# A change to a kernel

A Trainium2 kernel in raw Bass. Each change is traced through the code before it is run; then its result is given, and at the end why.

## The inputs

From the reference program:

~~~python
D_MODEL = 1024
BATCH = 1
SEQ = 256
DEPTH = 2
HEAD_DIM = 64
N_SB = 6
N_DSA = 6
N_IDX = 8
IDX_DIM = 64
TOPK_MAX = 256
N_HG = 4
HG_DK = 128
HG_DV = 64
D_FF = 4 * D_MODEL
ROPE_THETA = 500000.0
ROT_DIM = HEAD_DIM // 4
Q_BLOCK = 128
HG_CHUNK = 64
EPS = 1e-6
F_MIN = 1e-12
NEG = -1e30
W_SB = N_SB * HEAD_DIM
W_DSA = N_DSA * HEAD_DIM
W_HF = N_HG * HG_DK
W_HV = N_HG * HG_DV
IDX_SCALE = (IDX_DIM * N_IDX) ** -0.5
SPLITS = (W_SB, W_SB, W_SB,
          W_DSA, HEAD_DIM, HEAD_DIM,
          N_IDX * IDX_DIM, IDX_DIM, N_IDX,
          W_HF, W_HF, W_HV, W_HV,
          D_MODEL, D_MODEL, D_MODEL)
D_IN = sum(SPLITS)
DEPTH_2 = 1
MEM_LEN = 256
GRID_W = 64
NA_HEADS = D_MODEL // (2 * HEAD_DIM)
NA_WIN_ROWS = 8
NA_WIN_COLS = 16
DIL_PAIRS = ((128, 1), (512, 4), (2048, 16))
DIL_GROUPS = len(DIL_PAIRS)
DIL_HEADS_PER_GROUP = D_MODEL // (4 * HEAD_DIM)
DIL_HEADS = DIL_GROUPS * DIL_HEADS_PER_GROUP
DIL_BLOCK = 128
MEM_HEADS = 4
T5_BUCKETS = 32
T5_MAX_DIST = 1024
def setup_inputs(seed=0):
    out = dict(first_inputs(seed))
    for name, value in second_inputs(seed + 1).items():
        if name != "x":
            out[name + "_2"] = value
    return out
def setup_inputs(seed=0):
    import zlib
    import numpy as np
    out = dict(_drawn_inputs(seed))
    spreads = {}
    factors = {'norm_mix': 3.234,
     'qn_dsa': 5.829,
     'kn_dsa': 6.961,
     'hgrn_lb': 3.562,
     'hgrn_onorm': 4.469,
     'g_mix_2': 8.0,
     'qk_gain_2': 4.251,
     't5_table_2': 4.041,
     'g_mem_2': 8.0,
     'b_r1_2': 64.0,
     'b_r2_2': 34.768,
     'na_rpb_2': 4.558,
     'g_ffn_2': 8.0}
    for name, (base, spread) in spreads.items():
        noise = np.random.default_rng([zlib.crc32(name.encode()), seed]).standard_normal(out[name].shape)
        drawn = base * np.exp(spread * noise) if base else spread * noise
        out[name] = jnp.asarray(drawn.astype(out[name].dtype))
    for name, factor in factors.items():
        out[name] = (out[name] * factor).astype(out[name].dtype)
    return out
~~~

## The kernel

This version passes the check below. Parts that the changes do not touch are left out, as marked.

~~~python
import math
from contextlib import ExitStack
import numpy as np
import concourse.bass as bass
from concourse import mybir
F32 = mybir.dt.float32
U32 = mybir.dt.uint32
ALU = mybir.AluOpType
ACT = mybir.ActivationFunctionType
AX = mybir.AxisListType
P = 128
T = 256
NT = T // P
D = 1024
KD = D // P
DEPTH = 2
HD = 64
# ... lines 18 to 20 left out
N_SB, N_DSA, N_IDX, N_HG, HG_DV, HG_CHUNK = 6, 6, 8, 4, 64, 64
# ... lines 22 to 33 left out
D_FF = 4 * D
# ... lines 35 to 45 left out
MSLOTS = 12
# ... lines 47 to 53 left out
PT_NEEDS = (5, 5, 6, 6, 2, 2, 2, 3, 3, 3, 4, 1)
DIL_UNITS, NA_UNITS = 4, 12
PT_GAIN = (0, 0, 1, 1, 2, 2, 2, 3, 3, 3, 4, 5)
# ... lines 57 to 63 stand in the diff
    c = [(n, "w_mem_kv_2", 0, 0, w) if n == "kv" else (n, "w_in", 0, COL[{"d": "dq", "si": "sv"}.get(n, n)], w)
         for n, w, _ in projections(l)]
    c += [(("g", j), "w_in", 0, COL["gsb"] + 512 * j, 512) for j in range(6)]
# ... lines 67 to 78 left out
        for kind, v in (("dl", u), ("dn", u - 1), ("dt", u - 2), ("dp", u - 3)):
# ... lines 80 to 83 left out
GATE_ORDER = ("m1", "m2", "m5", "m6", "m7", "m3", "m4")
def block2_steps():
# ... lines 86 to 107 left out
    for u in range(6, 19):
        four = unit(u)
# ... lines 110 to 125 left out
ROW_PLACE = {"m1": ("ty0", 0), "m5": ("ty0", 1), "m2": ("tx0", 0), "m6": ("tx0", 1), "m3": ("tx1", 0), "m7": ("tx1", 1),
             "m4": ("ty1", 0)}
ROW_STARTS = {"m1": "ty0", "m2": "tx0", "m7": "tx1", "m4": "ty1"}
ROW_ENDS = {"m5": "ty0", "m6": "tx0", "m3": "tx1", "m4": "ty1"}
WO_ORDER = (("m1", "m5", "m2", "m6", "m7", "m3", "m4"), GATE_ORDER)
# ... lines 131 to 137 stand in the diff
    def g(n=1):
# ... lines 139 to 152 stand in the diff
    att = attn_steps(N_DSA // 2 * NT)
    at = 0
    for j in range(LEVELS):
        n = 3 if j < 4 else 2
        s.append(("lm", j))
# ... lines 158 to 171 left out
class Banks:
# ... lines 173 to 177 left out
    def give(self, key, long=False, told=True):
        if long:
            b = RING + self.long_turn % 2
            self.long_turn += 1
        else:
            b = self.turn % self.ring
            self.turn += 1
        self.give_at(key, b, told)
    def give_at(self, key, b, told=True):
        assert key not in self.at, key
# ... lines 188 to 193 left out
        b, _, f = self.at[key]
        return self.full_sem[b], f + 1
    def freed(self, key):
        b, u, _ = self.at[key]
        return self.free_sem[b], u + 1
    def before(self, key):
        b, u, _ = self.at[key]
        return self.free_sem[b], u
def build(nc, a, out):
    ctx = ExitStack()
    with ctx:
# ... lines 205 to 207 left out
        def sem(name):
            return ctx.enter_context(nc.semaphore(name))
        CW = a["c_main"].shape[1]
# ... lines 211 to 214 left out
        hT = sb("hT", [P, KD, T])
        small = sb("small", [P, 512])
        REGION = 27712
        region = sb("region", [P, REGION + CW])
        cst = region[:, REGION:REGION + CW]
        class Cutter:
            def __init__(self, tile, end, at=0):
                self.tile, self.end, self.at = tile, end, at
            def cut(self, *dims):
                n = math.prod(dims)
                v = self.tile[:, self.at:self.at + n]
                self.at += n
                assert self.at <= self.end, self.at
                if len(dims) == 2:
                    v = v.rearrange("p (a b) -> p a b", a=dims[0])
                elif len(dims) == 3:
                    v = v.rearrange("p (a b c) -> p a b c", a=dims[0], b=dims[1])
                return v
# ... lines 233 to 271 left out
        A = Cutter(region, REGION)
        sqT, skT, sv = A.cut(3, T), A.cut(3, T), A.cut(NT, 384)
# ... lines 274 to 284 left out
        hqT = A.cut(N_HG, T)
        at_f = A.at
        fT = A.cut(N_HG, T)
# ... lines 288 to 292 left out
        sbL = A.cut(N_SB, 384)
# ... lines 294 to 301 left out
        at_hsg = A.at
        hsg = [Cutter(region, REGION, at_hsg + 256 * j).cut(T) for j in range(2)]
        A.at += 768
        gT = A.cut(24, T)
# ... lines 306 to 316 left out
        M = Cutter(region, REGION)
        hid = M.cut(NF, T)
        at_corners = M.at
        corners = [M.cut(8, P) for _ in range(2)]
# ... lines 321 to 342 left out
        own_flat = own_slot[:, :, :].rearrange("p k n -> p (k n)")
# ... lines 344 to 349 left out
        def prb2(u):
            if u % 3 == 0:
                return (own_flat if u < DIL_UNITS else hT_flat)[:, 0:1536]
            return xn2_flat[:, 0:1536] if u % 3 == 1 else PP[:, 0, 1536:3072]
        own_quarters = own_flat.rearrange("p (j k n) -> p j k n", j=4, k=4)
        low_quarters = Cutter(region, REGION).cut(2, 4, 256)
# ... lines 356 to 363 stand in the diff
        p_corners = Cutter(region, slot_at(7), slot_at(6) + 2048).cut(8, 256)
        def oT2(c):
# ... lines 366 to 381 left out
        eight = fine[3][:, :, 0:8]
# ... lines 383 to 406 left out
        bank_full = [sem(f"bank{b}_full") for b in range(8)]
        bank_free = [sem(f"bank{b}_free") for b in range(8)]
        slot_full = [sem(f"slot{j}_full") for j in range(MSLOTS)]
        (x_late_loaded, first_half_loaded, down_chunk_used, consts_loaded, x_loaded, first_loaded, eps_set, act_step, dve_step, ss_ready, ffn_squared, ffn_summed,
         rs_ready, diag_ready, log1p_ready, exp_z_ready, sp_ready, sba_ready, head_sums, head_std, R_ready, sig_ready, f_ready,
         logf_ready, level_exponents, level_exps, level_ready, o_sums, o_std, og_ready, rel_used, rowmax_ready,
         exps_ready, probs_ready, probsT_used, gates_ready, mix_ready, hid_ready, lb_shifted, lb_exps,
         mem_loaded, kv_stored, kv_loaded, dense_turned, dense_hT, t5_loaded, t5_masked, t5_stored, t5_copied, bias_loaded, seg_squared, seg_sums, seg_std, seg_normed,
# ... lines 415 to 421 stand in the diff
             "exps_ready probs_ready probsT_used gates_ready mix_ready hid_ready lb_shifted lb_exps "
             "mem_loaded kv_stored kv_loaded dense_turned dense_hT t5_loaded t5_masked t5_stored t5_copied bias_loaded seg_squared seg_sums seg_std seg_normed "
             "router_shifted router_exps gates_made gateT_ready gate_stored aT_ready sig2_ready "
# ... lines 425 to 431 stand in the diff
        chunk_at = {c[0]: n for n, c in enumerate(chunks)}
        arrive, slot_total = [], [0] * MSLOTS
        for n, c in enumerate(chunks):
            slot_total[n % SLOTS] += 16 * len(COLUMNS.get(c[0][1], ())) or 16 * {"w_br": 3, "w_down": 2}.get(c[2], 1)
            arrive.append((slot_full[n % SLOTS], slot_total[n % SLOTS]))
# ... lines 437 to 441 left out
        def slot(n):
            return ring[:, n % SLOTS, :, :]
        def by_expert(q, g):
            return q > 0 and not (q == QUADS - 1 and g > 0)
        bk = Banks(bank_full, bank_free)
        last_use = [None] * NCH
        def used(chunk, key):
            last_use[chunk_at[chunk]] = bk.full(key)
# ... lines 450 to 457 stand in the diff
            bk.give((l, "d", 0))
            give_turns(l, "hT", 1)
            bk.give((l, "d", 1))
            used((l, "d"), (l, "d", 1))
            for n, _, w in projections(l)[1:-4]:
# ... lines 463 to 467 left out
                if n in ("iq", "hi"):
# ... lines 469 to 472 left out
                    for part in (("iq",) if n == "iq" else ("hi", "hg")):
                        used((l, part), (l, "ty1", fam))
                elif n != "hg":
                    for m in range(w):
# ... lines 477 to 495 stand in the diff
                elif s[0] == "z":
                    for h in (2 * s[1], 2 * s[1] + 1):
                        bk.give((l, "z", h))
# ... lines 499 to 672 left out
        N_MIX, N_MEM, N_MLP, N_P, N_FFN = (0, 3), 1, (2, 4), 5, 6
        ACT_TURNS = {n: (0, 1) if n in (N_MIX[1], N_P) else (0, 2) for n in range(N_FFN)}
        def hid_done(l, tile):
            return hid_ready, 16 * l + 2 * (tile // 4 + 1)
        def up_weights(l, c):
# ... lines 678 to 689 stand in the diff
                w = slot(chunk_at[(l, "iq")])
                return [[w[:, 4 * kh:4 * kh + 4, 256 * fh:256 * fh + 256] for kh in range(2)] for fh in range(2)]
            return [[slot(chunk_at[(l, n)])[:, 4 * kh:4 * kh + 4, 0:256] for kh in range(2)] for n in ("hi", "hg")]
        def row_weight_sums(l, c):
            a21 = row_weights(l, c)[1][0]
# ... lines 695 to 700 left out
        def p_weight_sums_at(c):
            a21 = p_weights(c)[1][0]
            three = (own_flat[:, 0:1024], aux_flat[:, 1024:2048], own_flat[:, 3072:4096]) if c == 5 else \
                (PP[:, 0, 0:1024], PP[:, 1, 0:1024], aux_flat[:, 0:1024])
            s1, s2, s4 = [v.rearrange("p (k n) -> p k n", k=4) for v in three]
# ... lines 706 to 713 left out
        def wo_weight_sums(l, n):
            a21 = wo_weights(l, n)[1][0]
# ... lines 716 to 728 left out
        def load_chunk(queue, m):
# ... lines 730 to 732 left out
            if j != HALVES:
                flat = wslot[j].rearrange("p k n -> p (k n)")
                dst = flat.rearrange("p (e f) -> p e f", e=4)
            g, piece = c // 4, c % 4
            if by_expert(q, g):
                rows = a[("w1_2", "w3_2", "w2_2")[g]][0, 4 * q + piece].rearrange("(p k) n -> p (k n)", p=P)
                if j != HALVES:
                    queue.dma_start(flat, rows).then_inc(exp_arrive[m][0], 16)
                    return
                src = rows.rearrange("p (e f) -> p e f", e=4)
            elif g < 2 and q == 0:
                w = a[("w1_2", "w3_2")[g]][0, es].rearrange("e (c k p) n -> p c e k n", p=P, c=4)
                dst = dst.rearrange("p e (k n) -> p e k n", k=2)
                for e in range(4):
                    queue.dma_start(dst[:, e], w[:, piece, e]).then_inc(exp_arrive[m][0], 16)
# ... lines 748 to 766 left out
        def load_expert(queue, q, ex):
            src = a[("w1_2", "w3_2", "w2_2")[q % 3]][0, bass.ds(ex, 1), :, :].rearrange("e (k p) n -> p (e k) n", p=P)
            dst = wslot[q]
            if q % 3 == 2:
                dst = dst.rearrange("p k n -> p (k n)").rearrange("p (k n) -> p k n", k=4)
# ... lines 772 to 886 left out
        def _(pe):
# ... lines 888 to 894 left out
            def arrived(chunk):
                n = chunk_at[chunk]
                pe.wait_ge(*arrive[n])
                return slot(n)
            def wait_freed(keys):
                last = {}
                for k in keys:
                    s, v = bk.freed(k)
                    last[bk.bank(k)] = max(v, last.get(bk.bank(k), 0))
                for b in sorted(last):
                    pe.wait_ge(bank_free[b], last[b])
# ... lines 906 to 919 left out
            def feature_major(key, w, act, halves=(0, 1)):
                b = bank_of(key) if 0 in halves else psum[bk.bank(key)]
                for k in range(4 * halves[0], 4 * halves[-1] + 4):
                    t = mm(b[:, 0:T], w[:, k, :], act[:, k, :], start=(k == 0), stop=(k == KD - 1))
                if 1 in halves:
                    full(t, key)
# ... lines 926 to 998 left out
            def row_products(l, c):
                (a11, a12), (a21, a22) = row_weights(l, c)
                (b11, b12), (b21, b22) = raw_quarters()
                s1, s2, s3, s4 = row_weight_sums(l, c)
                r1, r2, r3, r4 = [gate_rows_sums[0][:, j] for j in range(4)]
                for part in (("iq",) if c == "iq" else ("hi", "hg")):
                    arrived((l, part))
                for n, m in enumerate(GATE_ORDER):
# ... lines 1007 to 1010 left out
                    if 2 <= n < 6:
                        pe.wait_ge(row_quarter_sums, 8 * l + 4 * ROW_SEVENS.index(c) + n - 1)
# ... lines 1013 to 1020 left out
            def p_product(c, m):
                (a11, a12), (a21, a22) = p_weights(c)
                (b11, b12), (b21, b22) = h_quarters()
                s1, s2, s3, s4 = p_weight_sums_at(c)
                r1, r2, r3, r4 = [p_row_sums_at[:, j] for j in range(4)]
# ... lines 1026 to 1032 left out
                if 2 <= n < 6:
                    pe.wait_ge(p_quarter_sums, 4 * P_SEVENS.index(c) + n - 1)
# ... lines 1035 to 1042 left out
            def wo_product(l, n, m):
                (a11, a12), (a21, a22) = wo_weights(l, n)
                (b11, b12), (b21, b22) = mix_quarters()
                s1, s2, s3, s4 = wo_weight_sums(l, n)
                r1, r2, r3, r4 = [wo_row_sums_at[:, j] for j in range(4)]
# ... lines 1048 to 1062 left out
                if m in ROW_ENDS:
                    full(t, (l, ROW_ENDS[m], "wo", n))
            def gate_product(l, c, t2, m):
# ... lines 1066 to 1083 stand in the diff
                b = psum[bk.bank((l, {"ux": "gx", "uy": "gy"}[name], c, t2))][:, P * place:P * place + P]
                for k in range(4):
                    t = mm(b, left[:, k, P * t2:P * t2 + P], right[:, k, :], start=(k == 0), stop=(k == 3))
# ... lines 1087 to 1089 left out
            for l in range(DEPTH):
# ... lines 1091 to 1115 left out
                for s in MIX:
# ... lines 1117 to 1123 left out
                    elif kind == "rt":
                        pe.wait_ge(R_ready, l + 1)
                        b, c = bank_of(key), s[1]
                        for i in range(NT):
# ... lines 1128 to 1138 stand in the diff
                            for g in range(DIL_G):
                                b = bank_of((2, "t5", g))
                                t = mm(b[0:4, :], t5_tab[:, 4 * g:4 * g + 4], t5_onehot[:, 512 * g:512 * g + 512],
# ... lines 1142 to 1149 stand in the diff
                        for hh, r in enumerate(rows):
                            t = mm(b[hh][:, T:T + P], skT[r, c, P:T], sqT[r, c, P:T], start=False, stop=True)
# ... lines 1152 to 1175 left out
                    elif kind == "ix":
                        i, j = s[1], s[2]
                        if i == 0 and j == 0:
                            wait_freed([(l, "rt", c) for c in range(9)])
# ... lines 1180 to 1189 left out
                    elif kind == "hl" and s[1] < LAST:
                        j = s[1]
                        half = HG_CHUNK >> (j - 1)
# ... lines 1193 to 1210 left out
                    elif kind == "ho":
                        pe.wait_ge(rows_copied, 2 * l + 2)
                        wait_freed([(l, "hj"), (l, "hx"), (l, "hl", LAST, 0), (l, "hl", LAST, 1)])
# ... lines 1214 to 1554 left out
        def _(act):
            A_ = nc.scalar.activation
            steps = [0]
            def link(ins):
                ins.then_inc(act_step, 1)
                steps[0] += 1
                act.wait_ge(act_step, steps[0])
            def read(key):
                act.wait_ge(*bk.full(key))
                return psum[bk.bank(key)]
            def free(ins, key):
                ins.then_inc(bank_free[bk.bank(key)], 1)
# ... lines 1567 to 1584 left out
            def seg_square(j):
# ... lines 1586 to 1599 left out
                dst = (squares if j else mem_squares)[:, 0:NT * w].rearrange("p (i f) -> p i f", i=NT)
                A_(dst, src, ACT.Square).then_inc(seg_squared, 1)
            def seg_sqrt(j):
                nh = segments[j][2]
                act.wait_ge(seg_sums, j + 1)
                A_(seg_sd[:, :, 0:nh], seg_ss[:, :, 0:nh], ACT.Sqrt, bias=eps_c, scale=1.0 / HD).then_inc(seg_std, 1)
            def attention(at, kind, u):
                segs, i, _ = at.duos[u]
                U, w = at.first + u, P * at.tiles(u) * len(at.duos[u][0])
                if kind == "dl":
                    if len(at.parts(u)) > 1:
                        act.wait_ge(rowmax_ready, at.in_parts(u))
                    for hh in range(2):
                        if len(at.parts(u)) == 1:
                            act.wait_ge(*bk.freed((at.tag, "dl", u, 0, hh)))
# ... lines 1615 to 1629 left out
            def row_m1(l, c):
                A_(row_corners[:, 6, :], read((l, "ty0", c))[:, 0:256], ACT.Copy).then_inc(row_m1_copied, 1)
                act.wait_ge(*bk.freed((l, "ty1", c)))
                return row_corners[:, 0:4, :].rearrange("p (f i) n -> p f i n", f=2)
            act.wait_ge(eps_set, 1)
            for l in range(DEPTH):
# ... lines 1636 to 1644 left out
                A_(sd14, ss14, ACT.Sqrt, bias=eps_c, scale=1.0 / HD).then_inc(head_std, 1)
                four = row_m1(l, "iq")
# ... lines 1647 to 1655 left out
                four = row_m1(l, "hh")
# ... lines 1657 to 1659 left out
                for i in range(NT):
                    A_(hsg[i], four[:, 1, i, :], ACT.Sigmoid, scale=r_[i]).then_inc(sig_ready, 1)
# ... lines 1662 to 1671 left out
                for s in MIX:
                    kind, key = s[0], (l,) + s
                    if kind == "g":
                        if l == 0 and s[1] == 0:
# ... lines 1676 to 1686 stand in the diff
                    elif kind == "gs":
                        n = 24 - LATE_GATES
# ... lines 1689 to 1705 stand in the diff
                        free(A_(RT[:, s[1], :], read(key)[:, 0:T], ACT.Copy), key)
                    elif kind == "z":
                        for h in (2 * s[1], 2 * s[1] + 1):
                            t = A_(sbL[:, h, :], read((l, "z", h))[:, 0:384], ACT.Abs)
                        link(t)
                        two = sbL[:, 2 * s[1]:2 * s[1] + 2, :]
                        A_(two, two, ACT.Exp, scale=-1.0).then_inc(exp_z_ready, 1)
                    elif kind == "ln":
# ... lines 1714 to 1718 left out
                        A_(fT, fT, ACT.Ln).then_inc(logf_ready, 1)
                    elif kind == "u":
                        two = sbL[:, 2 * s[1]:2 * s[1] + 2, :]
                        for h in (2 * s[1], 2 * s[1] + 1):
                            act.wait_ge(*bk.freed((l, "u", h)))
# ... lines 1724 to 1744 left out
                    elif kind == "on":
                        act.wait_ge(o_sums, l + 1)
                        A_(sd8, ss8, ACT.Sqrt, bias=eps_c, scale=1.0 / HD).then_inc(o_std, 1)
# ... lines 1748 to 1751 left out
                for n in range(2):
                    if n:
                        act.wait_ge(wo_added, 2 * l + 1)
                    A_(row_corners[:, 6, :], read((l, "ty0", "wo", n))[:, 0:256], ACT.Copy).then_inc(wo_m1_copied, 1)
                norm(N_MLP[l])
                tiles = hid.rearrange("p (c f t) n -> p c t f n", f=2, t=2)
                for n in range(16):
                    c, t2 = n // 2, n % 2
                    A_(corners[t2][:, 6, :], read((l, "uy", c, t2))[:, 0:P], ACT.Copy).then_inc(m1_copied, 1)
                    act.wait_ge(*bk.freed((l, "uy", c, t2)))
                    four = corners[t2][:, 0:4, :]
                    link(A_(four, four, ACT.Relu))
                    A_(tiles[:, c, t2], four.rearrange("p (f i) t -> p f (i t)", f=2), ACT.Square).then_inc(hid_ready, 1)
# ... lines 1765 to 1771 left out
            for st in B2:
                if st[0] == "p" and st[3] == 1 and P_ORDER.index(st[1]) % 2 == 0:
                    projected(st[1], st[2])
                elif st[0] == "pk":
# ... lines 1776 to 1778 left out
                    four = p_corners[:, 0:4, :].rearrange("p (f i) n -> p f i n", f=2)
# ... lines 1780 to 1846 left out
        def _(dve):
            V = nc.vector
            steps = [0]
            def link(ins):
                ins.then_inc(dve_step, 1)
                steps[0] += 1
                dve.wait_ge(dve_step, steps[0])
            def read(key):
                dve.wait_ge(*bk.full(key))
                return psum[bk.bank(key)]
            def free(ins, key):
                ins.then_inc(bank_free[bk.bank(key)], 1)
            def own(key):
                dve.wait_ge(*bk.freed(key))
            def bc(ap, dims):
                return ap.broadcast_to([P] + dims)
# ... lines 1863 to 2032 left out
            def p_row_quarter_sums():
# ... lines 2034 to 2036 left out
                r1, r2, r3, r4 = [p_row_sums_at[:, j] for j in range(4)]
# ... lines 2038 to 2041 left out
            def p_weight_sums(c):
                dve.wait_ge(*arrive[chunk_at[(2, ("p", c))]])
                (a11, a12), (a21, a22) = p_weights(c)
                s1, s2, s3, s4 = p_weight_sums_at(c)
# ... lines 2046 to 2051 left out
                V.tensor_tensor(s4, a12, s2, ALU.subtract).then_inc(p_quarter_sums, 1)
            def p_corner_sums(c):
# ... lines 2054 to 2057 left out
                eight = p_corners.rearrange("p (a b) n -> p a b n", a=2)
                pairs = p_corners.rearrange("p (a b) n -> p a b n", b=2)
# ... lines 2060 to 2068 left out
            def wo_sums(l, m):
                (b11, b12), (b21, b22) = mix_quarters()
                r1, r2, r3, r4 = [wo_row_sums_at[:, j] for j in range(4)]
                if m in (1, 2, 4, 5):
                    if m == 1:
                        dve.wait_ge(*arrive[chunk_at[(l, ("wo", 0))]])
                    (a11, a12), (a21, a22) = wo_weights(l, 0)
                    s1, s2, s3, s4 = wo_weight_sums(l, 0)
# ... lines 2077 to 2083 left out
                elif m == 3:
                    dve.wait_ge(mix_ready, KD * l + 4)
                    V.tensor_tensor(r1, b12, b11, ALU.subtract).then_inc(wo_row_sums, 1)
                elif m == 7:
                    dve.wait_ge(mix_ready, KD * l + 8)
                    dve.wait_ge(wo_row_sums, 4 * l + 1)
                    V.tensor_tensor(r2, b22, r1, ALU.subtract).then_inc(wo_row_sums, 1)
                    V.tensor_tensor(r3, b22, b12, ALU.subtract).then_inc(wo_row_sums, 1)
                    dve.wait_ge(wo_row_sums, 4 * l + 2)
                    V.tensor_tensor(r4, r2, b21, ALU.subtract).then_inc(wo_row_sums, 1)
            def second_wo_sums(l):
                dve.wait_ge(*arrive[chunk_at[(l, ("wo", 1))]])
                (a11, a12), (a21, a22) = wo_weights(l, 1)
                s1, s2, s3, s4 = wo_weight_sums(l, 1)
                V.tensor_tensor(s1, a21, a22, ALU.add).then_inc(wo_quarter_sums, 1)
                dve.wait_ge(wo_quarter_sums, 8 * l + 5)
                V.tensor_tensor(s2, s1, a11, ALU.subtract).then_inc(wo_quarter_sums, 1)
                V.tensor_tensor(s3, a11, a21, ALU.subtract).then_inc(wo_quarter_sums, 1)
                dve.wait_ge(wo_quarter_sums, 8 * l + 6)
                V.tensor_tensor(s4, a12, s2, ALU.subtract).then_inc(wo_quarter_sums, 1)
            def wo_corner_sums(l, n):
                dve.wait_ge(wo_m1_copied, 2 * l + n + 1)
                eight = row_corners.rearrange("p (a b) n -> p a b n", a=2)
                pairs = row_corners.rearrange("p (a b) n -> p a b n", b=2)
# ... lines 2108 to 2118 left out
                four = row_corners[:, 0:4, :].rearrange("p (f i) n -> p f i n", f=2)
                for i in range(NT):
# ... lines 2121 to 2137 stand in the diff
                link(V.tensor_tensor(r1, b12, b11, ALU.subtract))
                link(V.tensor_tensor(r2, b22, r1, ALU.subtract))
# ... lines 2140 to 2160 stand in the diff
                dve.wait_ge(*hid_done(l, 17 + 2 * c4))
                if c4 >= 2:
                    dve.wait_ge(down_chunk_used, 7 * l + c4 - 1)
                (a11, a12), (a21, a22) = down_rows(c4)
# ... lines 2165 to 2175 left out
                V.tensor_tensor(asum[:, 4], a12, a22, ALU.subtract).then_inc(sums_ready, 1)
# ... lines 2177 to 2189 left out
            for l in range(DEPTH):
# ... lines 2191 to 2196 left out
                for i in range(NT):
                    dve.wait_ge(*bk.freed((l, "d", i)))
# ... lines 2199 to 2226 left out
                for k in (0, 4):
                    t = V.tensor_tensor(hT[:, k:k + 4, :], hR[:, k:k + 4, :], bc(rsb, [4, T]), ALU.mult)
                free(t, (l, "rsb"))
                own((l, "rsb"))
                gate_weight_sums(l, "hf")
# ... lines 2232 to 2241 stand in the diff
                    seg_norm(0)
                for s in MIX:
# ... lines 2244 to 2252 stand in the diff
                            free(V.tensor_tensor(t5_rows[:, cs], read(key)[0:4, :], t5_rows[:, cs], ALU.add), key)
                            own(key)
                            V.tensor_copy(t5_rows[:, cs], t5_rows[:, cs]).then_inc(t5_masked, 1)
                    elif kind == "ln":
                        for c in range(3):
# ... lines 2258 to 2265 left out
                            V.tensor_tensor(two, two, bc(sbmask.unsqueeze(1), [2, 384]), ALU.mult).then_inc(sp_ready, 1)
# ... lines 2267 to 2269 left out
                    elif kind == "hp":
                        for m in range(N_HG):
                            if m < 2:
                                dve.wait_ge(seven_sigmoids, 6 * l + m + 1)
# ... lines 2274 to 2277 left out
                        V.tensor_scalar(fT, fT, F_MIN, None, ALU.max).then_inc(f_ready, 1)
# ... lines 2279 to 2286 left out
                    elif kind == "ix":
                        i, j = s[1], s[2]
                        n = l * 16 + 8 * i + j
                        dve.wait_ge(*bk.freed(key))
# ... lines 2291 to 2310 left out
                    elif kind == "lv":
                        j, e = s[1], E[s[1] % 2]
                        if j < 2:
                            dve.wait_ge(*bk.full((l, "rt", 8)))
                        elif j == 2:
                            dve.wait_ge(*bk.full((l, "hx")))
                        else:
                            dve.wait_ge(*bk.full((l, "hl", j - 2, 0)))
# ... lines 2319 to 2331 left out
                        else:
                            half = HG_CHUNK >> (j - 1)
# ... lines 2334 to 2343 left out
                    elif kind == "lm":
                        j, e = s[1], E[s[1] % 2]
                        dve.wait_ge(level_exps, l * LEVELS + j + 1)
                        if j == LAST:
                            V.tensor_tensor(KF[:, :, 0, :], fT[:, :, 0:P], kT[:, :, 0:P], ALU.mult)
                            V.tensor_tensor(KF[:, :, 1, ::-1], fT[:, :, P:T], kT[:, :, P:T], ALU.mult)
                            V.tensor_tensor(e, e, hqT, ALU.mult).then_inc(level_ready, 1)
                            continue
                        half = P if j == 0 else HG_CHUNK >> (j - 1)
# ... lines 2353 to 2363 left out
                    elif kind == "hl":
                        j, hp = s[1], s[2]
# ... lines 2366 to 2373 left out
                        half = HG_CHUNK >> (j - 1)
                        src = read(key)[:, :].rearrange("p (h i m c) -> p h i m c", h=N_HG, i=NT, c=half)
                        for i in range(NT):
                            dst = attT[:, :, i, :].rearrange("p h (m s c) -> p h m s c", s=2, c=half)[:, :, :, 1, :]
                            msk = hgmask[:, j - 1, i, :].rearrange("p (m c) -> p m c", c=half).unsqueeze(1)
                            t = V.copy_predicated(dst, bc(msk, [N_HG, HG_CHUNK // half, half]).bitcast(U32), src[:, :, i])
                        free(t, key)
# ... lines 2381 to 2387 stand in the diff
                        dve.wait_ge(*bk.freed(key))
                        link(V.tensor_tensor(og2, og, og, ALU.mult))
# ... lines 2390 to 2400 left out
                for m in range(KD):
                    y = ymul[m % 2]
                    if m % 4 == 0:
                        dve.wait_ge(seven_sigmoids, 6 * l + 4 + m // 2)
# ... lines 2405 to 2694 left out
~~~

## The check

Each version is built for the chip and then run in the instruction-level simulator with its race detector on. The run must end, and the outputs must be finite and agree with the reference within bounds. A version can fail by a data race, a semaphore race, a deadlock, NaN or inf, wrong values, a read of memory that it has not written, or a refusal by the build. The simulator fills memory that was never written with NaN and refuses most reads of bytes that still belong to an earlier tile. The race detector takes semaphore waits and drains, with what follows from them, as order. Queue order serves between TensorE's matmuls and transposes, except in the row-tile case below; on another engine it does not order a compute instruction's write after an earlier compute instruction's read, whatever the distance. It also counts as data races, when nothing orders them, two engines on one PSUM bank and 32-partition quadrant, reads included; two matmuls from different row tiles of one tiling mode into one bank and quadrant; and two Pool instructions in which different Q7 cores both read or both write the same 16 partitions, the cores being counted from each operand's start partition. A wait on an engine's compute instruction covers its earlier compute instructions. Most reads of SBUF or PSUM bytes last written under another tensor's name are refused, padding included.

## Change 1, to the kernel above

~~~diff
--- before.py
+++ after.py
@@ -57,7 +57,6 @@
 PROJ = (("d", 512, 2), ("iq", 512, 2), ("kv", 512, 2), ("hi", 256, 2), ("hg", 256, 2), ("si", 456, 2),
         ("hf", 512, 4), ("hq", 512, 4), ("sk", 384, 3), ("sq", 384, 3))
 COLUMNS = {"d": (("dq", 448), ("ik", 64)), "si": (("sv", 384), ("dv", 64), ("iw", 8))}
-FM = {n: (n, w - 1) for n, _, w in PROJ[-4:]}
 def projections(l):
     return [p for p in PROJ if l == 0 or p[0] != "kv"]
 def chunks_of_layer(l):
@@ -131,7 +130,12 @@
 TURNS_AT = "m7"
 LEVELS = 7
 LAST = LEVELS - 1
-SEVENS = ("hf", 4, 5)
+SEVENS = ("hf", "hq", "skq", 4, 5)
+SEVEN_TILES = {"hf": 2, "hq": 2, "skq": 3, 4: 2, 5: 2}
+SIGMOIDS = ("hf", 4, 5)
+def seven_no(c, t2):
+    return sum(SEVEN_TILES[b] for b in SEVENS[:SEVENS.index(c)]) + t2
+SEVEN_UNITS = seven_no(SEVENS[-1], SEVEN_TILES[SEVENS[-1]])
 GATE_STARTS, GATE_ENDS = {"m1": "gy", "m2": "gx"}, {"m3": "gx", "m4": "gy"}
 def mixer_steps():
     gates = iter([("g", m) for m in range(24 - LATE_GATES)])
@@ -139,14 +143,18 @@
         return [next(gates) for _ in range(n)]
     def gm(c, t2, *products):
         return [("gm", c, t2, m) for m in products]
+    def whole(c, t2):
+        return gm(c, t2, *GATE_ORDER)
+    def corners(c, t2):
+        return [("gc", c, t2), ("gf", c, t2)]
     s = []
-    s += gm("hf", 0, *GATE_ORDER) + [("gc", "hf", 0), ("gf", "hf", 0)]
-    s += gm("hf", 1, *GATE_ORDER) + [("gc", "hf", 1), ("gf", "hf", 1), ("hq", 0)]
-    s += [("rt", c) for c in range(9)] + [("hj",)] + [("hq", m) for m in range(1, 4)]
-    s.append(("hp",))
+    s += whole("hf", 0) + corners("hf", 0) + [("gw", "skq", 0)] + whole("hf", 1)
+    s += [("rt", c) for c in range(9)] + [("hj",)] + corners("hf", 1) + [("gw", "skq", 1)]
+    s += whole("hq", 0) + corners("hq", 0) + whole("hq", 1) + corners("hq", 1) + [("hp",)]
     half = N_IDX // 2
-    s += [("ix", 0, j) for j in range(half)] + [("sk", 0)] + [("ix", 0, j) for j in range(half, N_IDX)] + [("tk", 0)]
-    s += [("sk", m) for m in (1, 2)] + [("sq", m) for m in range(3)] + [("t5",)]
+    s += whole("skq", 0) + [("ix", 0, j) for j in range(half)] + corners("skq", 0)
+    s += whole("skq", 1) + [("ix", 0, j) for j in range(half, N_IDX)] + [("tk", 0)] + corners("skq", 1)
+    s += whole("skq", 2) + corners("skq", 2) + [("t5",)]
     s += [("ix", 1, j) for j in range(N_IDX)] + [("tk", 1)]
     s += [("z", c) for c in range(3)] + g(2) + [("ln",)] + g(2)
     s += [("u", c) for c in range(3)] + g(2) + [("hs",), ("lv", 0), ("lv", 1), ("o", 0), ("o", 1)] + g() + [("o", 2)]
@@ -356,8 +364,14 @@
         prT_quarter = Cutter(region, REGION, at_prT).cut(4, 256)
         row_corners = Cutter(region, REGION, at_RT).cut(8, 256)
         gate_rows_sums = [Cutter(region, REGION, at).cut(4, 4, P) for at in (at_os, at_R)]
+        own_three = own_flat[:, 0:3072].rearrange("p (j k n) -> p j k n", j=2, k=4)
+        sbL_quarter = sbL.rearrange("p h w -> p (h w)")[:, 0:1536].rearrange("p (k n) -> p k n", k=4)
+        hsg_both = Cutter(region, REGION, at_hsg).cut(512)
         gate_corners = [Cutter(region, REGION, at_f + 1024 + 1024 * j).cut(8, P) for j in range(2)]
         gT_flat = gT.rearrange("p m t -> p (m t)")
+        head_corners = [gT_flat[:, 1024 * j:1024 * j + 1024].rearrange("p (a t) -> p a t", a=8) for j in range(2)]
+        def seven_corners(c, t2):
+            return head_corners[t2 % 2] if c == "skq" else gate_corners[t2]
         t5_onehot, t5_tab = gT_flat[0:32, 2048:3584], gT_flat[0:32, 5120:5132]
         t5_rows = gT_flat[0:4, 3584:5120]
         p_row_sums_at = xn2_flat.rearrange("p (j k t) -> p j k t", j=4, k=4)
@@ -415,7 +429,7 @@
          router_shifted, router_exps, gates_made, gateT_ready, gate_stored, aT_ready, sig2_ready,
          dense_rows, out_stored, na_stored, zeros_set, picks_made, pick_ready, put0_ready, h_rows_ready, overflow_known, experts_up, dense_step, expert_chunk_used, sums_done,
          sums_ready, neg_rs_ready, up_sums_ready, h_sums_ready, m1_copied, last_half_loaded, row_quarter_sums, raw_row_sums, row_m1_copied, rows_copied, row_corners_used, wo_quarter_sums, wo_row_sums, wo_m1_copied, wo_added, p_quarter_sums, p_row_sums, p_m1_copied, p_rows_copied,
-         quarter_sums_ready, row_sums_ready, seven_m1_copied, seven_sigmoids) = [sem(n) for n in (
+         quarter_sums_ready, row_sums_ready, seven_m1_copied, seven_sigmoids, heads_copied, hq_made) = [sem(n) for n in (
              "x_late_loaded first_half_loaded down_chunk_used consts_loaded x_loaded first_loaded eps_set act_step dve_step ss_ready ffn_squared ffn_summed "
              "rs_ready diag_ready log1p_ready exp_z_ready sp_ready sba_ready head_sums head_std R_ready sig_ready f_ready "
              "logf_ready level_exponents level_exps level_ready o_sums o_std og_ready rel_used rowmax_ready "
@@ -425,7 +439,7 @@
              "dense_rows out_stored na_stored zeros_set "
              "picks_made pick_ready put0_ready h_rows_ready overflow_known experts_up dense_step expert_chunk_used sums_done "
              "sums_ready neg_rs_ready up_sums_ready h_sums_ready m1_copied last_half_loaded row_quarter_sums raw_row_sums row_m1_copied rows_copied row_corners_used wo_quarter_sums wo_row_sums wo_m1_copied wo_added p_quarter_sums p_row_sums p_m1_copied p_rows_copied "
-             "quarter_sums_ready row_sums_ready seven_m1_copied seven_sigmoids").split()]
+             "quarter_sums_ready row_sums_ready seven_m1_copied seven_sigmoids heads_copied hq_made").split()]
         gate_row = [sem(f"gate_row{j}") for j in range(2)]
         chunks = chunks_of_layer(0) + chunks_of_layer(1) + chunks_of_block2()
         NCH = len(chunks)
@@ -450,8 +464,8 @@
         def give_turns(l, name, half):
             for j in (2 * half, 2 * half + 1):
                 bk.give((l, name, j))
-        def seven_chunk(c):
-            return c if c in FM else ("g", c)
+        def seven_chunks(c):
+            return ("sk", "sq") if c == "skq" else (c,) if c in ("hf", "hq") else (("g", c),)
         for l in range(DEPTH):
             if l == 0:
                 give_turns(l, "hT", 0)
@@ -477,19 +491,18 @@
                         bk.give((l, n, m))
                     used((l, n), (l, n, w - 1))
             for s in MIX:
-                if s[0] in ("rt", "hj", "ix", "hl", "hx", "ho", "oht", "o") or s[0] in FM:
+                if s[0] in ("rt", "hj", "ix", "hl", "hx", "ho", "oht", "o"):
                     bk.give((l,) + s)
-                    if s in FM.values():
-                        used((l, s[0]), (l,) + s)
                 elif s[0] == "g":
                     bk.give((l,) + s, long=s[1] in BESIDE_HEADS)
                     if s[1] % 4 == 3:
                         used((l, ("g", s[1] // 4)), (l,) + s)
                 elif s[0] == "gm":
                     if s[3] in GATE_STARTS:
-                        bk.give((l, GATE_STARTS[s[3]]) + s[1:3])
-                    if s[2:] == (1, GATE_ORDER[-1]):
-                        used((l, seven_chunk(s[1])), (l, "gy", s[1], 1))
+                        bk.give((l, GATE_STARTS[s[3]]) + s[1:3], long=s[1:3] == ("skq", 1))
+                    if s[2:] == (SEVEN_TILES[s[1]] - 1, GATE_ORDER[-1]):
+                        for part in seven_chunks(s[1]):
+                            used((l, part), (l, "gy") + s[1:3])
                 elif s[0] == "t5" and l == 0:
                     for g in range(DIL_G):
                         bk.give((2, "t5", g))
@@ -678,12 +691,18 @@
             w = slot(chunk_at[(l, ("up", c))])
             return [[w[:, 4 * kh:4 * kh + 4, 256 * fh:256 * fh + 256] for kh in range(2)] for fh in range(2)]
         def gate_weights(l, c):
-            w = slot(chunk_at[(l, seven_chunk(c))])
+            if c == "skq":
+                return [[slot(chunk_at[(l, n)])[:, 4 * kh:4 * kh + 4, 0:384] for kh in range(2)] for n in ("sk", "sq")]
+            w = slot(chunk_at[(l, seven_chunks(c)[0])])
             return [[w[:, 4 * kh:4 * kh + 4, 256 * fh:256 * fh + 256] for kh in range(2)] for fh in range(2)]
         def gate_sums(l, c):
             own_, a21 = own_quarters, gate_weights(l, c)[1][0]
             if c in ("hf", 4):
                 return own_[:, 0], own_[:, 1], a21, own_[:, 2]
+            if c == "hq":
+                return own_[:, 3], low_quarters[:, 0], a21, prT_quarter
+            if c == "skq":
+                return sbL_quarter, own_three[:, 0], a21, own_three[:, 1]
             return own_[:, 3], low_quarters[:, 0], a21, low_quarters[:, 1]
         def row_weights(l, c):
             if c == "iq":
@@ -1066,18 +1085,20 @@
                 (a11, a12), (a21, a22) = gate_weights(l, c)
                 (b11, b12), (b21, b22) = h_quarters()
                 s1, s2, s3, s4 = gate_sums(l, c)
-                r1, r2, r3, r4 = [gate_rows_sums[c not in FM][:, j] for j in range(4)]
+                r1, r2, r3, r4 = [gate_rows_sums[c in (4, 5)][:, j] for j in range(4)]
+                n = 4 * (len(SEVENS) * l + SEVENS.index(c))
                 left, right = {"m1": (a11, b11), "m2": (a12, b21), "m3": (s4, b22), "m4": (a22, r4),
                                "m5": (s1, r1), "m6": (s2, r2), "m7": (s3, r3)}[m]
                 if t2 == 0:
                     if m == "m1":
                         if c == "hf":
                             wait_freed([(l, "rsb")])
-                        arrived((l, seven_chunk(c)))
+                        for part in seven_chunks(c):
+                            arrived((l, part))
                     elif m == "m5" and c in ("hf", 4):
                         pe.wait_ge(row_sums_ready, 2 * l + 1 + (c == 4))
                     if m in GATE_ORDER[2:6]:
-                        pe.wait_ge(quarter_sums_ready, 12 * l + 4 * SEVENS.index(c) + GATE_ORDER.index(m) - 1)
+                        pe.wait_ge(quarter_sums_ready, n + (3 if c == "skq" and m == "m6" else GATE_ORDER.index(m) - 1))
                 if m in GATE_STARTS:
                     bank_of((l, GATE_STARTS[m], c, t2))
                 name, place = UP_PLACE[m]
@@ -1128,11 +1149,6 @@
                             t = turn(b[:, i * P:(i + 1) * P], R[:, i, 2 * c:2 * c + 2, :].rearrange("p h d -> p (h d)"),
                                      ident)
                         full(t, key)
-                    elif kind in FM:
-                        rows = [slice(HD * hh, HD * hh + HD) for hh in range(2)]
-                        if s[1] == 0:
-                            w = arrived((l, kind))
-                        feature_major(key, w[:, :, P * s[1]:P * s[1] + P], hT)
                     elif kind == "t5":
                         if l == 0:
                             pe.wait_ge(t5_loaded, 48)
@@ -1142,8 +1158,8 @@
                                        start=True, stop=True)
                                 full(t, (2, "t5", g))
                     elif kind == "z":
-                        c = s[1]
-                        wait_freed([(l, n, c) for n in ("sq", "sk")])
+                        c, rows = s[1], [slice(HD * hh, HD * hh + HD) for hh in range(2)]
+                        pe.wait_ge(heads_copied, 3 * l + c + 1)
                         b = [bank_of((l, "z", 2 * c + hh)) for hh in range(2)]
                         for hh, r in enumerate(rows):
                             mm(b[hh][:, 0:T], skT[r, c, 0:P], sqT[r, c, :], start=True, stop=False)
@@ -1676,11 +1692,25 @@
                             act.wait_ge(t5_stored, 16)
                         free(A_(gT[:, s[1], :], read(key)[:, 0:T], ACT.Copy), key)
                     elif kind == "gc":
-                        A_(gate_corners[s[2]][:, 6, :], read((l, "gy") + s[1:])[:, 0:P], ACT.Copy).then_inc(seven_m1_copied, 1)
+                        A_(seven_corners(*s[1:])[:, 6, :], read((l, "gy") + s[1:])[:, 0:P], ACT.Copy).then_inc(seven_m1_copied, 1)
+                    elif s[:2] == ("gf", "hq"):
+                        t2 = s[2]
+                        act.wait_ge(*bk.freed((l, "gy", "hq", t2)))
+                        if t2 == 0:
+                            act.wait_ge(row_corners_used, l + 1)
+                        else:
+                            act.wait_ge(hq_made, 2 * l + 1)
+                        A_(hsg_both, gate_corners[t2][:, 0:4, :].rearrange("p m t -> p (m t)"), ACT.Sigmoid).then_inc(sig_ready, 1)
+                    elif s[:2] == ("gf", "skq"):
+                        t2 = s[2]
+                        act.wait_ge(*bk.freed((l, "gy", "skq", t2)))
+                        halves = seven_corners("skq", t2)[:, 0:4, :].rearrange("p (f i) t -> p f (i t)", f=2)
+                        A_(skT[:, t2, :], halves[:, 0], ACT.Copy)
+                        A_(sqT[:, t2, :], halves[:, 1], ACT.Copy, scale=HD ** -0.5).then_inc(heads_copied, 1)
                     elif kind == "gf":
                         c, t2 = s[1:]
                         act.wait_ge(*bk.freed((l, "gy", c, t2)))
-                        dst = fT if c in FM else gT[:, 4 * c:4 * c + 4, :]
+                        dst = fT if c == "hf" else gT[:, 4 * c:4 * c + 4, :]
                         A_(dst.rearrange("p (f t) n -> p t f n", f=2)[:, t2],
                            gate_corners[t2][:, 0:4, :].rearrange("p (f i) t -> p f (i t)", f=2), ACT.Sigmoid
                            ).then_inc(seven_sigmoids, 1)
@@ -1689,17 +1719,6 @@
                         for m in range(n):
                             act.wait_ge(*bk.freed((l, "g", m)))
                         A_(gT[:, 0:n, :], gT[:, 0:n, :], ACT.Sigmoid).then_inc(gates_ready, 1)
-                    elif kind == "hq":
-                        m = s[1]
-                        if m < 2:
-                            act.wait_ge(row_corners_used, l + 1)
-                        else:
-                            act.wait_ge(*bk.freed((l, "hq", m - 2)))
-                        A_(hsg[m % 2], read(key)[:, 0:T], ACT.Sigmoid).then_inc(sig_ready, 1)
-                    elif kind == "sk":
-                        free(A_(skT[:, s[1], :], read(key)[:, 0:T], ACT.Copy), key)
-                    elif kind == "sq":
-                        free(A_(sqT[:, s[1], :], read(key)[:, 0:T], ACT.Copy, scale=HD ** -0.5), key)
                     elif kind == "rt" and s[1] % 2 == 0:
                         if s[1] == 0:
                             act.wait_ge(row_corners_used, l + 1)
@@ -2121,17 +2140,26 @@
                     xs = x[:, i, 512 * n:512 * n + 512].rearrange("p (f n) -> p f n", f=2)
                     t = V.tensor_tensor(xs, four[:, :, i, :], xs, ALU.add)
                 t.then_inc(wo_added, 1)
-            def gate_weight_sums(l, c):
-                dve.wait_ge(*arrive[chunk_at[(l, seven_chunk(c))]])
+            def gate_weight_sums(l, c, part=None):
+                for n in seven_chunks(c):
+                    dve.wait_ge(*arrive[chunk_at[(l, n)]])
                 (a11, a12), (a21, a22) = gate_weights(l, c)
                 s1, s2, s3, s4 = gate_sums(l, c)
-                n = 12 * l + 4 * SEVENS.index(c)
+                n = 4 * (len(SEVENS) * l + SEVENS.index(c))
+                if part == 1:
+                    dve.wait_ge(quarter_sums_ready, n + 2)
+                    V.tensor_tensor(s2, s1, a11, ALU.subtract).then_inc(quarter_sums_ready, 1)
+                    dve.wait_ge(quarter_sums_ready, n + 3)
+                    V.tensor_tensor(s4, a12, s2, ALU.subtract).then_inc(quarter_sums_ready, 1)
+                    return
                 V.tensor_tensor(s1, a21, a22, ALU.add).then_inc(quarter_sums_ready, 1)
                 dve.wait_ge(quarter_sums_ready, n + 1)
-                V.tensor_tensor(s2, s1, a11, ALU.subtract).then_inc(quarter_sums_ready, 1)
+                if part is None:
+                    V.tensor_tensor(s2, s1, a11, ALU.subtract).then_inc(quarter_sums_ready, 1)
                 V.tensor_tensor(s3, a11, a21, ALU.subtract).then_inc(quarter_sums_ready, 1)
-                dve.wait_ge(quarter_sums_ready, n + 2)
-                V.tensor_tensor(s4, a12, s2, ALU.subtract).then_inc(quarter_sums_ready, 1)
+                if part is None:
+                    dve.wait_ge(quarter_sums_ready, n + 2)
+                    V.tensor_tensor(s4, a12, s2, ALU.subtract).then_inc(quarter_sums_ready, 1)
             def gate_row_sums(late):
                 (b11, b12), (b21, b22) = h_quarters()
                 r1, r2, r3, r4 = [gate_rows_sums[late][:, j] for j in range(4)]
@@ -2140,21 +2168,26 @@
                 V.tensor_tensor(r3, b22, b12, ALU.subtract)
                 V.tensor_tensor(r4, r2, b21, ALU.subtract).then_inc(row_sums_ready, 1)
             def gate_corner_sums(l, c, t2):
-                n = 6 * l + 2 * SEVENS.index(c) + t2
-                if n >= 2:
-                    dve.wait_ge(seven_sigmoids, n - 1)
+                if c == "hq":
+                    dve.wait_ge(seven_sigmoids, 6 * l + t2 + 1)
+                elif c == "skq":
+                    if t2 == 2:
+                        dve.wait_ge(heads_copied, 3 * l + 1)
+                elif (l, c) != (0, "hf"):
+                    dve.wait_ge(seven_sigmoids, 6 * l + 2 * SIGMOIDS.index(c) + t2 - 1)
+                four = seven_corners(c, t2)
                 x_, y_ = read((l, "gx", c, t2)), read((l, "gy", c, t2))
-                eight = gate_corners[t2].rearrange("p (a b) t -> p a b t", a=2)
-                pairs = gate_corners[t2].rearrange("p (a b) t -> p a b t", b=2)
+                eight = four.rearrange("p (a b) t -> p a b t", a=2)
+                pairs = four.rearrange("p (a b) t -> p a b t", b=2)
                 m5, m4 = y_[:, P:2 * P], y_[:, 2 * P:3 * P]
-                dve.wait_ge(seven_m1_copied, n + 1)
-                link(V.tensor_tensor(eight[:, :, 0, :], bc(gate_corners[t2][:, 6, :].unsqueeze(1), [2, P]),
+                dve.wait_ge(seven_m1_copied, SEVEN_UNITS * l + seven_no(c, t2) + 1)
+                link(V.tensor_tensor(eight[:, :, 0, :], bc(four[:, 6, :].unsqueeze(1), [2, P]),
                                      x_[:, 0:T].rearrange("p (a t) -> p a t", a=2), ALU.add))
-                free(V.tensor_tensor(eight[:, :, 1, :], bc(gate_corners[t2][:, 4, :].unsqueeze(1), [2, P]),
+                free(V.tensor_tensor(eight[:, :, 1, :], bc(four[:, 4, :].unsqueeze(1), [2, P]),
                                      x_[:, T:2 * T].rearrange("p (a t) -> p a t", a=2), ALU.add), (l, "gx", c, t2))
                 own((l, "gx", c, t2))
                 V.tensor_tensor(pairs[:, 0:2, 1, :], eight[:, :, 1, :], bc(m5.unsqueeze(1), [2, P]), ALU.add)
-                free(V.tensor_tensor(gate_corners[t2][:, 2, :], gate_corners[t2][:, 5, :], m4, ALU.subtract),
+                free(V.tensor_tensor(four[:, 2, :], four[:, 5, :], m4, ALU.subtract),
                      (l, "gy", c, t2))
             def down_sums(l, c4):
                 dve.wait_ge(*arrive[chunk_at[(l, ("down", c4))]])
@@ -2232,10 +2265,11 @@
                 row_corner_sums(l, "hh")
                 gate_row_sums(0)
                 for i in range(NT):
-                    dve.wait_ge(sig_ready, 6 * l + i + 1)
+                    dve.wait_ge(sig_ready, 4 * l + i + 1)
                     t = V.scalar_tensor_tensor(out=hgs[:, i, :], in0=row_corners[:, 2 + i, :],
                                                scalar=rs[:, N_MIX[l], i:i + 1], in1=hsg[i], op0=ALU.mult, op1=ALU.mult)
                 t.then_inc(row_corners_used, 1)
+                gate_weight_sums(l, "hq")
                 if l == 0:
                     lower_bounds()
                     seg_sum(0)
@@ -2244,9 +2278,12 @@
                     kind, key = s[0], (l,) + s
                     if kind == "rt" and s[1] % 2 == 1:
                         free(V.tensor_copy(RT[:, s[1], :], read(key)[:, 0:T]), key)
-                    elif kind == "hq":
-                        dve.wait_ge(sig_ready, 6 * l + s[1] + 3)
-                        free(V.tensor_tensor(hqT[:, s[1], :], read(key)[:, 0:T], hsg[s[1] % 2], ALU.mult), key)
+                    elif s[:2] == ("gf", "hq"):
+                        t2 = s[2]
+                        dve.wait_ge(sig_ready, 4 * l + t2 + 3)
+                        V.tensor_tensor(hqT.rearrange("p (f t) n -> p t f n", f=2)[:, t2],
+                                        gate_corners[t2][:, 0:4, :].rearrange("p (f i) t -> p f (i t)", f=2),
+                                        hsg_both.rearrange("p (f n) -> p f n", f=2), ALU.mult).then_inc(hq_made, 1)
                     elif kind == "t5" and l == 0:
                         for g in range(DIL_G):
                             key, cs = (2, "t5", g), slice(512 * g, 512 * g + 512)
@@ -2381,7 +2418,7 @@
                     elif kind == "gt":
                         gate_row_sums(1)
                     elif kind == "gw":
-                        gate_weight_sums(l, s[1])
+                        gate_weight_sums(l, *s[1:])
                     elif kind == "gc":
                         gate_corner_sums(l, *s[1:])
                     elif kind == "ho":
~~~

### Trace

1. Hunks in the diff's order.
 - `FM` is dropped. `SEVENS` becomes `("hf", "hq", "skq", 4, 5)` with tile counts 2, 2, 3, 2, 2, so `SEVEN_UNITS` = 11.
 - `mixer_steps` reorders the early steps. `hf` tile 1's corners now follow `rt` 0..8 and `hj`. `hq`, `sk` and `sq` become seven-product blocks.
 - New views: `own_three` (two of 1536 words), `sbL_quarter` (1536), `hsg_both` (512), `head_corners` (gT words 0..2047).
 - New semaphores: `heads_copied`, `hq_made`.
 - Bank bookkeeping: plain `hq`/`sk`/`sq` keys go. `gx`/`gy` of ("skq", 1) take long banks.
 - `gate_weights`/`gate_sums`: operands for the new blocks.
 - PE: waits on `quarter_sums_ready` rebased to 4*(5l + index); `z` waits on `heads_copied`.
 - ACT: `gf` for `hq` and `skq`; the old `hq`, `sk`, `sq` branches go.
 - DVE: split `gate_weight_sums`, new waits in `gate_corner_sums`, `sig_ready` counted 4 per layer, the `hq` product.

2. `quarter_sums_ready`, l = 0. `hf` makes 1..4 and `hq` 5..8, both before MIX. `skq` part 0 makes 9 (s1) and 10 (s3). Part 1 waits 10, then makes 11 (s2), waits 11, makes 12 (s4). On PE with n = 8, m5 (s1) waits 9; m6 (s2) waits 8+3 = 11; m7 (s3) waits 11; m3 (s4) waits 12. Each operand is covered. For l = 1 the base is 20, and blocks 4 and 5 of layer 0 take 13..20, so the counts join.

3. `seven_m1_copied`: `gc` runs hf 0, 1; hq 0, 1; skq 0, 1, 2; then 4 and 5, if the unprinted tail keeps the old order. `seven_no` gives 0,1,2,3,4,5,6,7.. and DVE waits one more than that. The count per layer, 11, matches.

4. Are the row-sum and weight-sum buffers overwritten too early? `own_quarters` 0..2 are words 0..3071, read by PE for `hf`. `skq` part 1 writes `own_three` over those words. It stands after `gc hf 1` on DVE, which reads `gy` of tile 1 after its full mark, and PE matmuls complete in order, so `hf` has been read. Part 0 writes only `sbL_quarter` and sk/sq weights: s3 goes into a21 (sq's upper half), which no product uses. What lives in `at_os`, `prT` and the low region at those moments is in left-out lines, so nothing is concluded from it.

5. Write after read in `head_corners[0]`: skq tile 2 reuses tile 0's buffer. DVE waits `heads_copied` 3l+1, whose increment sits on the second ACT copy of tile 0 and covers the first. Later ACT writes gT tile 0 at `g` 0; PE issues that product after `z` 2, which waited `heads_copied` 3l+3, and ACT waits the bank's full mark. Ordered.

6. `hsg_both`: tile 0 waits `row_corners_used`, i.e. the last DVE reads of `hsg`. Tile 1 waits `hq_made` 2l+1, i.e. the first DVE product. `sig_ready` values are 4l+1, 2 from the rows and 4l+3, 4 from `hq`. These agree.

7. PSUM turns. New order: `whole("hf", 0) + corners("hf", 0) + [("gw", "skq", 0)] + whole("hf", 1)`, then `[("rt", c) for c in range(9)] + [("hj",)] + corners("hf", 1)`. The bookkeeping loop gives a bank in that order. `hf` is not long, since `long=s[1:3] == ("skq", 1)`, so `gy hf 1` takes `b = self.turn % self.ring`.
 How large is the ring? Long keys use `RING + self.long_turn % 2` and there are eight banks (`range(8)`), so RING is at most 6. `self.ring` is set in a left-out line but cannot exceed 8.

8. By hand with a ring of 6, turn t modulo 6 for `gy hf 1`:
 - t: gy hf 1; t+1: gx hf 1; t+2..t+5: rt 0, 1, 2, 3.
 - t+6: rt 4, on the bank of gy hf 1; t+7: rt 5, on the bank of gx hf 1.
 `before(key)` is the bank's free semaphore at the prior number of uses, so rt 4 needs gy hf 1 freed. `freed` for both keys is raised only in `gate_corner_sums`, by `free(..., (l, "gx", c, t2))` and `free(..., (l, "gy", c, t2))` on DVE.

9. Can DVE reach that call? DVE walks `for s in MIX`. After `gw skq 0` it meets rt 1: `free(V.tensor_copy(RT[:, s[1], :], read(key)[:, 0:T]), key)`. `read` waits for the bank's full mark. rt 1 and rt 3 are produced by PE without trouble and get copied. rt 5 comes next, still ahead of `gc hf 1`. PE takes its steps in the same order and stands at rt 4, waiting for gy hf 1 to be freed. So rt 5 is never filled, DVE waits at rt 5, and `gc hf 1` is never issued.

10. Can another engine break the circle? ACT copies even `rt`: it frees rt 0 and rt 2, then waits at rt 4 for PE. Its own `gc hf 1` copy stands after rt 8 as well, and it frees neither bank anyway. With a ring of 8 the turns shift by two: rt 6 lands on gy hf 1's bank, PE stops at rt 6, and DVE stops at rt 7. The result is the same. Only a ring of more than ten entries, which eight banks cannot give, would clear nine `rt` and `hj` before the corners.

11. Did the old order have this? There ("gc", "hf", 1) and ("gf", "hf", 1) preceded `rt`, so both banks were freed before the nine turns. The move of `corners("hf", 1)` is what makes the cycle. The left-out body of `bank_of` could matter only if it did not wait for the bank; matmuls over an unread result would then be wrong, and `before` exists for that wait.

12. Remaining places: skq 0 with ix 0..3 uses six turns before its corners, with no seventh; skq 1 has the long banks, so ix 4..7 cannot block on it. Those two stretches do not repeat the cycle.

13. Weighing: the counts, in-place sums and new buffers close where printed. The bank cycle is met in layer 0 on every schedule, before any output: PE at rt 4 (or rt 6), DVE at rt 5 (or rt 7). The forecast is a deadlock.

Verdict before the run: it deadlocks (chance of passing: 6 in 100).

### Result

The version deadlocked.

~~~text
DeadlockException: Deadlock detected!
simulate(): machine quiescent with 18 timeline(s) still parked — deadlock:
  core 0 I-549: parked on SemWait { wait: SyncWait { sync_type: semaphore, id: 174, ant_name: Some("t5_masked"), wait_mode: sem_ge_imm, wait_value: Some(3), wait_reg: None }, receive_overhead_ns: 8 }
  core 0 I-6652: parked on SemWait { wait: SyncWait { sync_type: semaphore, id: 101, ant_name: Some("bank1_full"), wait_mode: sem_ge_imm, wait_value: Some(6), wait_reg: None }, receive_overhead_ns: 8 }
  core 0 I-8039: parked on SemWait { wait: SyncWait { sync_type: semaphore, id: 102, ant_name: Some("bank2_full"), wait_mode: sem_ge_imm, wait_value: Some(6), wait_reg: None }, receive_overhead_ns: 7 }
[cut]
~~~

## Trying a fix

Steps 8 to 10 found this fault. The timelines parked for `bank1_full` at 6 and `bank2_full` at 6 fit ACT and DVE waiting at neighbouring even and odd `rt` turns, likely rt 4 and rt 5. `t5_masked` at 3 is a later consequence. The message is cut before any `bank_free` wait.

~~~diff
--- before.py
+++ after.py
@@ -149,6 +149,6 @@
         return [("gc", c, t2), ("gf", c, t2)]
     s = []
-    s += whole("hf", 0) + corners("hf", 0) + [("gw", "skq", 0)] + whole("hf", 1)
-    s += [("rt", c) for c in range(9)] + [("hj",)] + corners("hf", 1) + [("gw", "skq", 1)]
+    s += whole("hf", 0) + corners("hf", 0) + [("gw", "skq", 0)] + whole("hf", 1) + corners("hf", 1)
+    s += [("rt", c) for c in range(9)] + [("hj",)] + [("gw", "skq", 1)]
     s += whole("hq", 0) + corners("hq", 0) + whole("hq", 1) + corners("hq", 1) + [("hp",)]
     half = N_IDX // 2
~~~

DVE now frees both banks of `hf` tile 1 before it waits for any `rt`, so PE can take all nine turns. The bank order and the counts stay, and `gw skq 1` still follows the `hf` products. The remaining risk is a hidden race: `hp` may write over `gate_corners[1]` after the last `hq` product read it, since nothing printed waits for `hq_made` at 2l+2, and the left-out placements of the new buffers are unknown. Chance of passing: 66 in 100.

The patched version passed the check.

The pass confirms that moving `corners("hf", 1)` ahead of `rt` removes the deadlock; the patched version was not run on a chip. The patch cures the fault and keeps the seven-product blocks. It takes back only the new place of these corners: on ACT and DVE they stand ahead of the `rt` copies again. Corners after `rt` 3 would also break the cycle if the ring has at least six banks, which rests on a left-out line. The check did not report the race over `gate_corners[1]` that the forecast feared.

## Why change 1 failed

Rule, from the code: a bank is reused only after its earlier holder is freed, and the release of a hold on a bank of the ring must not wait, on the engine that frees or on an engine that it waits for, on a turn that comes as many ring turns after the hold as the ring has banks, or more. Before the change, the corners of `hf` tile 1 came ahead of `rt`, so DVE freed `gy` and `gx` without needing any later turn. A chip would hang too: the waits are in the program, and the Trainium skill lists unsatisfiable semaphore waits as a cause of hangs.

The trace in hindsight. The forecast was right. Steps 8 and 9 decided it, and the patched version's pass bears them out. The ring's size, `self.ring` and `bank_of` rested on left-out lines.

Step 4, "a21 (sq's upper half)": a21 is `[1][0]`, k 0 to 3 of `sq`, its first half; that no product uses it holds.

Step 10, "a ring of more than ten entries ... would clear nine `rt` and `hj`": with `gy` and `gx` held that takes 2 + 9 + 1 = 12. Eleven would already break the cycle if neither ACT nor DVE reads `hj` ahead of these corners; the code that reads it is left out.

To carry over. When a step that frees PSUM banks moves later in a schedule, count the ring turns given between the hold and its release, and check whether the engine that frees, or an engine that it waits for, must first read a result that needs one of those banks.
